# A change to a kernel

A Trainium2 kernel in raw Bass. Each change is traced through the code before it is run; then its result is given, and at the end why.

## The inputs

From the reference program:

~~~python
D_MODEL = 1024
BATCH = 1
SEQ = 512
DEPTH = 2
HEAD_DIM = 64
GROUP_HEADS = 4
GROUP_WIDTH = GROUP_HEADS * HEAD_DIM
N_GROUPS = 4
MIX_WIDTH = N_GROUPS * GROUP_WIDTH
BLOCK = 128
NEG_INF = -1e30
FOX_H = GROUP_HEADS
FOX_BIAS_INIT = 3.0
MLA_H = GROUP_HEADS
MLA_Q_RANK = D_MODEL // 4
MLA_KV_RANK = D_MODEL // 8
MLA_NOPE = HEAD_DIM
MLA_ROPE = HEAD_DIM // 2
MLA_V = HEAD_DIM
ROPE_THETA = 10000.0
SB_H = GROUP_HEADS
SWA_H = GROUP_HEADS
SWA_KV_H = 2
WINDOW = 128
D_FF = ((8 * D_MODEL + 767) // 768) * 256
ALPHA = (2.0 * DEPTH) ** 0.25
BETA = (8.0 * DEPTH) ** -0.25
SPLIT_SIZES = (
    FOX_H * HEAD_DIM, FOX_H * HEAD_DIM, FOX_H * HEAD_DIM, FOX_H,
    MLA_Q_RANK, MLA_KV_RANK, MLA_ROPE,
    SB_H * HEAD_DIM, SB_H * HEAD_DIM, SB_H * HEAD_DIM,
    SWA_H * HEAD_DIM, SWA_KV_H * HEAD_DIM, SWA_KV_H * HEAD_DIM,
)
IN_WIDTH = sum(SPLIT_SIZES)
MIX_WIDTH_2 = D_MODEL
DA_WIDTH = MIX_WIDTH_2 // 2
SC_WIDTH = MIX_WIDTH_2 // 4
DA_HEAD_DIM = 64
Q_BLOCK = 128
def setup_inputs(seed=0):
    out = dict(first_inputs(seed))
    for name, value in second_inputs(seed + 1).items():
        if name != "x":
            out[name + "_2"] = value
    return out
def setup_inputs(seed=0):
    import zlib
    import numpy as np
    out = dict(_drawn_inputs(seed))
    spreads = {}
    factors = {'fox_b_f': 26.392,
     'mla_g_q': 8.0,
     'mla_g_kv': 4.183,
     'swa_sinks': 3.68,
     'mix_g': 2.832,
     'ffn1_norm_2': 4.28,
     'lam_k1_2': 5.857,
     'lam_k2_2': 8.0,
     'subln_gain_2': 20.45,
     'lru_conv_b_2': 13.626,
     'lru_ba_2': 170.939,
     'lru_bx_2': 64.0,
     'ffn2_norm_2': 6.345,
     'final_norm_2': 21.102,
     'mix_norm_2': 3.077,
     'lru_wa_2': 3.109}
    for name, (base, spread) in spreads.items():
        noise = np.random.default_rng([zlib.crc32(name.encode()), seed]).standard_normal(out[name].shape)
        drawn = base * np.exp(spread * noise) if base else spread * noise
        out[name] = __import__('jax').numpy.asarray(drawn.astype(out[name].dtype))
    for name, factor in factors.items():
        out[name] = (out[name] * factor).astype(out[name].dtype)
    return out
~~~

## The kernel

This version passes the check below. Parts that the changes do not touch are left out, as marked.

~~~python
from contextlib import ExitStack, contextmanager
import math
import numpy as np
import concourse.bass as bass
from concourse import mybir
F32 = mybir.dt.float32
F32R = mybir.dt.float32r
ALU = mybir.AluOpType
ACT = mybir.ActivationFunctionType
AX = mybir.AxisListType
P = 128
D = 1024
S = 512
DEPTH = 2
HD = 64
DC = D // P
# ... lines 17 to 20 left out
ALPHA = (2.0 * DEPTH) ** 0.25
# ... lines 22 to 33 left out
C2 = dict(ffn1=0, mix=8, ffn2=16, sc_w=24, lru_w=30, lru_b=38, ba=40, bx=42, lam=44, subln=46,
          final=47, lq1=55, lk1=56, lq2=57, lk2=58)
# ... lines 36 to 41 left out
LN_HALVED = dict(ln1=DC - 2, ln2=DC - 1)
LN_LAG = 3
LN_SOURCE = dict(ln1=("wo",), ln2=("ffn", "down"))
def ln_parts(tag):
    first = LN_HALVED[tag]
    return [(c, None) for c in range(first)] + [(c, s) for s in range(2) for c in range(first, DC)]
def ln_key(tag, c, s, *name):
    return (*(name or LN_SOURCE[tag]), c) + (() if c < LN_HALVED[tag] else (s,))
# ... lines 50 to 78 left out
def diff_filler_ended(n):
    return next((key for key, _, end in DIFF_FILLERS if end == n), None)
# ... lines 81 to 97 left out
def filler_ended(n):
    return next((key for key, _, end in FILLERS if end == n), None)
# ... lines 100 to 135 left out
class Signal:
# ... lines 137 to 158 left out
    def done(self, key, n=1):
        key = self.here(key)
        assert key not in self.events, (self.name, key)
        self.total += n
        self.events[key] = [self.total, {}]
        self.open[-1].append(key)
        self.counts.found[self.name] = self.events
        return self.sem, n
# ... lines 167 to 169 left out
    def count(self, found, rounds=None):
        value, loops = self.counts.known[self.name][found]
        here = {name: i for name, _, i in self.counts.loops}
# ... lines 173 to 175 left out
    def after(self, key, rounds=None):
# ... lines 177 to 184 left out
    def slot(self, key, depth):
# ... lines 186 to 188 left out
        assert all(each % depth == 0 for each, _ in loops.values()), (self.name, key, loops)
        return (value - self.credit - 1) % depth
def build(nc, t, known):
    counts = Counts(known)
    loop = counts.loop
    with ExitStack() as ctx:
        def sb(name, shape, dt=F32):
            return ctx.enter_context(nc.sbuf_tensor(name, shape, dt))
        def overlay(*entries):
            with ExitStack() as scope:
                return [scope.enter_context(nc.sbuf_tensor(*entry)) for entry in entries]
        counts.signals = []
        def signal(name, credit=0):
            s = Signal(counts, ctx.enter_context(nc.semaphore(name)), name, credit)
            counts.signals.append(s)
            return s
        resid = sb("resid", [P, DC, S])
        raw = sb("raw", [P, SLOTS, UNIT])
        w_hi = sb("w_hi", [P, SLOTS, UNIT], F32R)
        w_lo = sb("w_lo", [P, SLOTS, UNIT], F32R)
        ident = sb("ident", [P, P])
        ident_r = sb("ident_r", [P, P], F32R)
        mask_r = sb("mask_r", [P, P], F32R)
        strict_r = sb("strict_r", [P, P], F32R)
        ones = sb("ones", [P, P])
        zero = sb("zero", [P, 2])
        par1 = sb("par1", [P, N1])
        par2 = sb("par2", [P, N2 + 2])
        small = sb("small", [P, 128])
        cum = sb("cum", [4, S])
# ... lines 219 to 226 stand in the diff
        sb("place_of_factors", [P, 5 * S])
        work = sb("work", [P, 4, S])
        xn_hi, xn_lo = overlay(("xn_hi", [P, DC, S], F32R), ("xn_lo", [P, DC, S], F32R))
        sb("place_of_xn", [P, 2 * DC * S])
        h_hi, h_lo = overlay(("h_hi", [P, FC, S], F32R), ("h_lo", [P, FC, S], F32R))
        (qmix, fox_k, fox_v, sb_k, sw_v, swa_k, mla_q, mla_k, mla_v, alibi, cq, rope,
         lat_hi, lat_lo) = overlay(
            ("qmix", [P, DC, S], F32), ("fox_k", [P, 2, S], F32), ("fox_v", [P, TT, 256], F32),
            ("sb_k", [P, 2, S], F32), ("sw_v", [P, TT, 384], F32), ("swa_k", [P, S], F32),
            ("mla_q", [P, 4, S], F32), ("mla_k", [P, 4, S], F32), ("mla_v", [P, TT, 256], F32),
            ("alibi", [P, 4, 256], F32R), ("cq", [P, 3, S], F32), ("rope", [P, 4, S], F32),
            ("lat_hi", [P, 3, S], F32R), ("lat_lo", [P, 3, S], F32R))
        _, probs, probs_t = overlay(("kept_through_attention", [P, 30, S], F32), ("probs", [P, 8, S], F32),
                                    ("probs_t", [P, 2, turned_at(TT), P], F32))
        group_squares = fox_k
        mix2, mix_hi, mix_lo_place, probs2, probs2_t, t5_hi, gate_i = overlay(
            ("mix2", [P, DC, S], F32), ("mix_hi", [P, DC, S], F32R), ("mix_lo", [P, DC, S], F32R),
            ("probs2", [P, 8, S], F32), ("probs2_t", [P, 2, turned_at(TT), P], F32), ("t5_hi", [P, 8, 256], F32R),
            ("gate_i", [P, 2, S], F32))
        _, da_k, mix_hi_late, da_v, _, sc_c, factor_squared, lru_x, lru_g, xr, gate_r, _, _, mix_lo_heads = overlay(
# ... lines 247 to 255 left out
        bucket_of, rel, rel_far, rel_rows, rel_hi, rel_lo, bucket_r, _, t5_row = overlay(
# ... lines 257 to 259 left out
        sb("place_of_h", [P, 2 * FC * S])
        bank_a = [ctx.enter_context(nc.psum_tensor(f"bank_a{i}", [P, S], F32)) for i in range(2)]
        bank_v = [ctx.enter_context(nc.psum_tensor(f"bank_v{i}", [P, S], F32)) for i in range(2)]
        bank_s = [ctx.enter_context(nc.psum_tensor(f"bank_s{i}", [P, S], F32)) for i in range(4)]
        stat_bank = bank_s[3]
        out_in_scores = bank_s[1]
        def first_place(c, s):
            return ln_square[:, c % 2, HALVES[(c // 2) % 2 if s else 0]]
        def factor_banks(s):
            return bank_s[1 + s], bank_s[0 if s else 3]
        def final_column(tile):
            return (bank_s[3], bank_s[3], bank_s[1], bank_s[2])[tile][:, tile % 2:tile % 2 + 1]
        def final_factor(s):
            return bank_s[3 if s else 0][:, HALVES[0]]
        def mix_row_bank(g):
            return bank_s[0] if g == 2 else bank_s[3]
# ... lines 276 to 307 left out
        centered = signal("centered")
# ... lines 309 to 314 left out
        dve_step = signal("dve_step")
        def row_bank(h):
            return bank_s[s_read.slot(("diff", 3, TT - 1, h % 2), 4)]
        def early_end_bank(c):
            return bank_s[s_read.slot(("diff", 3, TT - 2, c), 4)]
# ... lines 320 to 323 left out
        def _(sp):
            for kind, n in HEAD:
                if kind == "x":
                    sp.dma_start(resid[:, n, :], t["x"][:, n, :]).then_inc(*x_in[n].done("x", 16))
# ... lines 328 to 334 left out
            for s, cut in enumerate(HALVES):
                for c in range(0, DC, 2):
                    sp.wait_ge(*scaled.after(("final", c + 1, s)))
                    sp.dma_start(t["out"][:, c:c + 2, cut], resid[:, c:c + 2, cut]).then_inc(*out_done.done(("out", c, s), 16))
            sp.wait_ge(*out_done.after(("out", DC - 2, 1)))
        @block.gpsimd
        def _(pool):
# ... lines 342 to 345 left out
            pool.memset(ones[:, :], 1.0).then_inc(*fills.done("ones"))
            pool.wait_ge(*fills.after("ones"))
            with loop(pool, "stream", UNITS // SLOTS - 1):
                for u in range(SLOTS):
                    pool.wait_ge(*raw_in[u].after("unit"))
                    pool.wait_ge(w_used.sem, w_split.before(("unit", u))[1])
                    pool.tensor_tensor(zero[:, 1:2], zero[:, 0:1], zero[:, 0:1], ALU.add)
# ... lines 353 to 357 left out
        def _(pe):
# ... lines 359 to 364 left out
            def s_banks(keys):
                pe.wait_ge(*s_read.before(keys[-1]))
                return [bank_s[s_read.slot(key, 4)] for key in keys]
# ... lines 368 to 370 left out
            def mm3(out, lhs_hi, lhs_lo, rhs_hi, rhs_lo, first, last):
                pe.matmul(out, lhs_hi, rhs_hi, start=first, stop=False)
                pe.matmul(out, lhs_hi, rhs_lo, start=False, stop=False)
                return pe.matmul(out, lhs_lo, rhs_hi, start=False, stop=last)
# ... lines 375 to 402 left out
                            mm.then_inc(*sums.done((tag, tile)))
                    mm.then_inc(*w_used.done((tag, "unit", n)))
            def token_sums(key, source, n=0, bank=stat_bank):
                for tile in range(TT):
                    mm = pe.matmul(bank[:, n + tile:n + tile + 1], source[:, tile * P:(tile + 1) * P],
                                   ones[:, 0:1], start=True, stop=True, skip_group_check=True)
                mm.then_inc(*sums.done(key))
            def to_rows(out, column, tiles=TT):
                for t in range(tiles):
                    ins = pe.transpose(out[:, t * P:(t + 1) * P], small[:, column + t:column + t + 1].to_broadcast([P, P]),
                                       ident[:, :])
                return ins
            def spread(tag, groups=1):
                pe.wait_ge(*factor_ready.after(tag))
                for g in range(groups):
                    to_rows(bank_s[g], g * TT).then_inc(*sums.done((tag, "spread", g)))
            def square_sums(tag, wait=None, source=work[:, 2, :]):
                pe.wait_ge(*(wait or added.after((tag, DC - 1))))
                token_sums((tag, "sum"), source)
            def early_sums(tag, ready, source):
                pe.wait_ge(*ready)
# ... lines 424 to 434 stand in the diff
                    of_sums.append((resid[:, c, :], v_read.after(ln_key(tag, c, s))))
                    of_squares.append((ln_square[:, c % 2, :], squared.after(ln_key(tag, c, s, tag))))
                for n, sources in enumerate((of_sums, of_squares)):
                    for _, ready in sources:
                        pe.wait_ge(*ready)
                    for t in range(2):
                        column = bank_s[0][:, 4 * s + 2 * n + t:4 * s + 2 * n + t + 1]
                        tile = slice((2 * s + t) * P, (2 * s + t + 1) * P)
                        for k, (source, _) in enumerate(sources):
                            mm = pe.matmul(column, source[:, tile], ones[:, 0:1], start=k == 0, stop=k == len(sources) - 1,
                                           skip_group_check=True)
                mm.then_inc(*sums.done((tag, "stats", s)))
            def ln_spread(tag, s):
                for n, name in enumerate(("rstd", "offset")):
                    pe.wait_ge(*factor_ready.after((tag, name, s)))
                    to_rows(factor_banks(s)[n][:, HALVES[1]], 16 * s + 10 + 2 * n, 2).then_inc(*sums.done((tag, name, s)))
            def out_chunks(bank, c, ks):
                u = w_used.slot(("wo", c), SLOTS)
                for k in ks:
                    if c == 0 or k < OUTS_IN_STREAM:
                        pe.wait_ge(*x_lo.after(("mixnorm", k)))
                    mm = mm3(bank[:, :], *w_tile(u, k), xn_hi[:, k, :], xn_lo[:, k, :], k == 0, k == DC - 1)
                return mm
            def project_out(tag):
# ... lines 459 to 465 left out
                banks[1] = v_bank(("wo", 1))
                chunks(1, range(0, 4))
                chunks(0, range(4, 6))
                chunks(1, range(4, 6))
                mix_row(3)
                chunks(2, range(OUTS_IN_STREAM, 6))
                for c in range(OPEN_OUTS):
                    chunks(c, range(6, 8)).then_inc(*w_used.done(("wo", c)))
                for c in range(OPEN_OUTS, DC - 2):
                    u = unit(("wo", c))
                    b = v_bank(("wo", c))
                    for k in range(DC):
                        if c == OPEN_OUTS and k == 4:
                            ln_shift_sum(tag)
                        mm = mm3(b[:, :], *w_tile(u, k), xn_hi[:, k, :], xn_lo[:, k, :], k == 0, k == DC - 1)
                    mm.then_inc(*w_used.done(("wo", c)))
                used = [unit(("wo", c)) for c in (DC - 2, DC - 1)]
                for s, cut in enumerate(HALVES):
                    for c, u in zip((DC - 2, DC - 1), used):
                        b = v_bank(("wo", c, s))
# ... lines 486 to 492 stand in the diff
            def project_halves(pairs, wait, lag, stats=None, spread_factors=None):
                units, banks = {}, {}
                for s, cut in enumerate(HALVES):
                    for n in range(DC + (len(pairs) - 1) * lag):
                        for p, pair in enumerate(pairs):
                            c = n - p * lag
                            if not 0 <= c < DC:
                                continue
                            if p == 0:
                                pe.wait_ge(*wait(c, s))
                            for key, bank in pair:
                                if key not in units:
                                    units[key], banks[key] = unit(key), bank(key)
                                mm = mm3(banks[key][:, cut], *w_tile(units[key], c), xn_hi[:, c, cut], xn_lo[:, c, cut],
                                         c == 0, c == DC - 1)
                                if s == 1 and c == DC - 1:
                                    mm.then_inc(*w_used.done(key))
                        if stats and s == 0 and n == 4:
                            stats()
                        if spread_factors and s == 0 and n == 7:
                            spread_factors()
            def final_sums(s, opened, closed):
                for tile in (2, 3, 0, 1):
                    column, rows = final_column(tile), slice(tile * P, (tile + 1) * P)
                    if tile // 2 in opened:
                        pe.matmul(column, work[:, 2, rows], ones[:, 0:1], start=True, stop=False, skip_group_check=True)
                    if tile // 2 in closed:
                        mm = pe.matmul(column, work[:, (DC - 1) % 2, rows], ones[:, 0:1], start=False, stop=True,
                                       skip_group_check=True)
                mm.then_inc(*sums.done(("final", "sum", s)))
            def final_spread(s):
                pe.wait_ge(*factor_ready.after(("final", s)))
                to_rows(final_factor(s), 32 + 2 * s, 2).then_inc(*sums.done(("final", "spread", s)))
            def down(tag, norm=None, done=1):
                for c in range(DC):
                    halves = HALVES if norm and c == DC - 1 else (slice(0, S),)
                    for s, cut in enumerate(halves):
                        key = (tag, "down", c, s) if len(halves) > 1 else (tag, "down", c)
                        b = v_bank(key)
                        for f in range(FC):
                            i = c * FC + f
                            if i % 8 == 0 and s == 0:
                                unit((tag, "wd", i // 8))
                            u = w_used.slot((tag, "wd", i // 8), SLOTS)
                            if c == 0 and f < 2 * done:
                                pe.wait_ge(*x_lo.after((tag, f"h{f // 2}", f % 2)))
                            elif c == 0:
                                pe.wait_ge(*x_lo.after((tag, "h", f % 2), f // 2 - done))
                            mm = mm3(b[:, cut], *w_tile(u, i % 8), h_hi[:, f, cut], h_lo[:, f, cut], f == 0, f == FC - 1)
                            if i % 8 == 7 and s == len(halves) - 1:
# ... lines 543 to 551 stand in the diff
                                pe.wait_ge(*squared.after(("final", DC - 1, 0)))
                                final_sums(0, (0, 1), (0,))
                            if s == 1 and f == 12 and norm == "final":
                                final_spread(0)
                    if norm and norm != "final" and c == 2:
                        ln_shift_sum(norm)
            def ffn_rest(tag, done=1):
                with loop(pe, tag, FC // 2 - done):
                    for k in range(2):
                        project((tag, "gate", k), a_bank)
                        project((tag, "up", k), v_bank)
            def ffn(tag, split, stats, norm=None):
                project((tag, "gate0", 0), a_bank, split)
                project((tag, "up0", 0), v_bank, inside={3: lambda: square_sums(*stats)})
                project((tag, "gate0", 1), a_bank, inside={2: lambda: spread(stats[0])})
                project((tag, "up0", 1), v_bank)
                ffn_rest(tag)
                down(tag, norm)
            def ffn_halves(tag):
                def first_sums():
                    with counts.within("layer1", DEPTH - 1):
                        ready = added.after(("first", DC - 1, 1))
                    square_sums("rms1", ready, ln_sum[:, :])
# ... lines 575 to 582 left out
            def bias_table():
# ... lines 584 to 586 left out
                for n in range(6):
                    b = bank_s[n] if n < 4 else a_bank(("t5", n))
# ... lines 589 to 648 left out
            def swa_scores(pair, i):
                lo, n, cut = max(i - 1, 0) * P, (i + 1) * P, slice(i * P, (i + 1) * P)
                for h, b in pair:
                    pe.matmul(b[:, n - lo:n - lo + 1], ones[0:1, :], par1[0:1, C1["sink"] + h:C1["sink"] + h + 1],
# ... lines 653 to 838 left out
            pe.wait_ge(*fills.after("ones"))
# ... lines 840 to 887 left out
            for l in counts.laps("layer2"):
# ... lines 889 to 898 left out
                pe.matmul(stat_bank[:, 8:10], ones[0:HD, :], small[0:HD, 64:66], start=True, stop=True,
# ... lines 900 to 921 left out
                ffn("ffn2", is_split("rms3"), ("rms3", None), "final" if l == DEPTH - 1 else None)
            with counts.within("layer2", DEPTH - 1):
                pe.wait_ge(*squared.after(("final", DC - 1, 1)))
# ... lines 925 to 927 left out
        def _(act):
# ... lines 929 to 943 left out
            def apply_norm(tag, groups, per, dest):
                for c in range(groups * per):
                    last = c % per == per - 1
                    act.wait_ge(*(scaled if last else value).after((tag, c)))
# ... lines 948 to 955 left out
            def gained(tag, column, ready):
                for c in range(DC):
                    ready(c)
                    act.activation(xn_hi[:, c, :], resid[:, c, :], ACT.Copy, scale=par2[:, column + c:column + c + 1]
# ... lines 960 to 962 left out
                    square((tag, c), resid[:, c, :], work[:, c % 2, :])
            def final_norm():
                for c in range(DC - 1):
                    act.wait_ge(*v_read.after(("ffn2", "down", c)))
                    if c >= 2:
                        act.wait_ge(*added.after(("final", max(c - 2, 1))))
                    square(("final", c), resid[:, c, :], work[:, c % 2, :])
                act.wait_ge(*added.after(("final", DC - 3)))
                act.activation(small[:, 30:31], ones[:, 0:1], ACT.Sqrt).then_inc(*act_step.done(("final", "root_table")))
                for s, cut in enumerate(HALVES):
                    act.wait_ge(*v_read.after(("ffn2", "down", DC - 1, s)))
                    square(("final", DC - 1, s), resid[:, DC - 1, cut], work[:, (DC - 1) % 2, cut])
                    act.wait_ge(*dve_step.after(("final", "var", s)))
                    act.activation(small[:, 16 + 2 * s:18 + 2 * s], small[:, 2 * s:2 * s + 2], ACT.Sqrt
                                   ).then_inc(*rooted.done(("final", s)))
            def first_square(c, s):
# ... lines 979 to 983 left out
                square(("first", c, s), resid[:, c, HALVES[s]], first_place(c, s))
            def norm_ln(tag, columns, last=False):
                g, b = (C1[x] for x in columns)
                def square_of(c, s):
                    act.wait_ge(*(centered.after((tag, c)) if c < 2 else v_read.after(ln_key(tag, c, s))))
# ... lines 989 to 992 left out
                    square(ln_key(tag, c, s, tag), resid[:, c, ln_cut(s)], ln_square[:, c % 2, ln_cut(s)])
# ... lines 994 to 997 left out
                def apply(s, at):
                    cut = HALVES[s]
                    for c in range(DC):
                        gain, bias = par1[:, g + c:g + c + 1], par1[:, b + c:b + c + 1]
                        hi_gain, hi_bias = (small[:, 64 + c:65 + c], small[:, 72 + c:73 + c]) if last else (gain, bias)
                        act.wait_ge(*scaled.after((tag, c, s)))
                        act.activation(xn_hi[:, c, cut], resid[:, c, cut], ACT.Identity, scale=hi_gain, bias=hi_bias
                                       ).then_inc(*x_hi.done((tag, c, s)))
                        act.activation(resid[:, c, cut], resid[:, c, cut], ACT.Identity, scale=gain, bias=bias
# ... lines 1007 to 1009 left out
                act.activation(small[:, 30:31], ones[:, 0:1], ACT.Sqrt).then_inc(*act_step.done((tag, "root_table")))
# ... lines 1011 to 1014 left out
                if last:
                    act.wait_ge(*dve_step.after((tag, "gained")))
                late = LN_HALVED[tag] < DC - 1
                apply(0, {0: lambda: square_of(DC - 2, 1) if late else None, 2: lambda: square_of(DC - 1, 1),
                          7: lambda: factors(1)})
                if last:
# ... lines 1021 to 1056 left out
            def exp_item(key, slot, n, item):
                act.wait_ge(*row_max.after(key))
                b = bank_s[s_read.slot(key, 4)]
# ... lines 1060 to 1081 left out
            def stick_item(n):
                tag, p, i = item_at(n)
                w = (i + 1) * P
                for k, h in enumerate(PAIRS["stick"][p]):
                    key = ("stick", h, i)
                    b = bank_s[s_read.slot(key, 4)]
# ... lines 1088 to 1090 left out
                    if item_at(n - 2)[0] == "stick":
                        _, q, j = item_at(n - 2)
# ... lines 1093 to 1144 left out
            for kind, n in HEAD:
                if kind == "x":
                    act.wait_ge(*x_in[n].after("x"))
                    split_hi_half("in1", n, 0, resid[:, n, HALVES[0]])
# ... lines 1149 to 1151 left out
            for c in range(DC):
                split_hi_half("in1", c, 1, resid[:, c, HALVES[1]])
# ... lines 1154 to 1158 left out
            for l in counts.laps("layer1"):
# ... lines 1160 to 1181 left out
                act.activation(f[:, 1, :], f[:, 1, :], ACT.Ln, bias=ones[0:4, 0:1]).then_inc(*act_step.done("f_ln"))
# ... lines 1183 to 1312 left out
        def _(dve):
            def v_bank(key):
                return bank_v[v_read.slot(key, 2)]
            def step(ins, key):
                ins.then_inc(*dve_step.done(key))
                dve.wait_ge(*dve_step.after(key))
# ... lines 1319 to 1322 left out
            def split_lo_half(tag, c, s):
                dve.wait_ge(*x_hi.after((tag, c, s)))
                dve.tensor_tensor(xn_lo[:, c, HALVES[s]], resid[:, c, HALVES[s]], xn_hi[:, c, HALVES[s]].bitcast(F32),
                                  ALU.subtract).then_inc(*x_lo.done((tag, c, s)))
            def inverse_root(tag, groups, n, eps, source=stat_bank):
                dve.tensor_scalar(small[:, 0:groups * TT], source[:, 0:groups * TT], 1.0 / n, eps,
                                  ALU.mult, ALU.add).then_inc(*dve_step.done((tag, "var")))
                inverse(tag, groups)
            def add_pair(key, a, b):
                dve.tensor_tensor(a, a, b, ALU.add).then_inc(*added.done(key))
# ... lines 1333 to 1335 left out
            def apply_norm(tag, groups, per, source, par, hi, lo):
                total = groups * per
                for c in range(total + 1):
                    if c < total:
                        g, last = c // per, c % per == per - 1
# ... lines 1341 to 1344 left out
                        dve.scalar_tensor_tensor(out=work[:, c % 4, :], in0=source(c), scalar=par(c), in1=bank_s[g][:, :],
                                                 op0=ALU.mult, op1=ALU.mult
                                                 ).then_inc(*(scaled if last else value).done((tag, c)))
                    if c:
                        split_lo(tag, c - 1, work[:, (c - 1) % 4, :], hi, lo)
            def accumulate(tag, c, out, chunk, ready=None):
                if c:
# ... lines 1352 to 1355 left out
                    dve.tensor_tensor(out, chunk(0) if c == 1 else out, chunk(c), ALU.add).then_inc(*added.done((tag, c)))
            def sum_squares(tag, c):
                accumulate(tag, c, work[:, 2, :], lambda c: work[:, c % 2, :], squared.after((tag, c)))
            def factor(tag):
                dve.wait_ge(*sums.after((tag, "sum")))
                inverse_root(tag, 1, D, 1e-6)
                dve.wait_ge(*sums.after((tag, "spread", 0)))
                step(dve.tensor_copy(scale_by[:, :], bank_s[0][:, :]), (tag, "factor"))
            def gained_lo(tag, column, c):
                dve.wait_ge(*x_hi.after((tag, c)))
                dve.scalar_tensor_tensor(out=xn_lo[:, c, :], in0=resid[:, c, :], scalar=par2[:, column + c:column + c + 1],
                                         in1=xn_hi[:, c, :].bitcast(F32), op0=ALU.mult, op1=ALU.subtract
                                         ).then_inc(*x_lo.done((tag, c)))
                sum_squares(tag, c)
            def times_factor(out, signalled, ready, source=None):
                dve.wait_ge(*ready)
                dve.tensor_tensor(out, out if source is None else source, scale_by[:, :], ALU.mult).then_inc(*signalled)
            def col(par, table, name, c=0):
                return par[:, table[name] + c:table[name] + c + 1]
            def first_add(c, s):
                dve.wait_ge(*squared.after(("first", c, s)))
                if c > 1:
                    dve.wait_ge(*added.after(("first", c - 1, s)))
                dve.tensor_tensor(ln_sum[:, HALVES[s]], first_place(0, s) if c == 1 else ln_sum[:, HALVES[s]],
                                  first_place(c, s), ALU.add).then_inc(*added.done(("first", c, s)))
            def norm_ln(tag, ready, last=False):
# ... lines 1382 to 1388 stand in the diff
                    dve.wait_ge(*ready(c, s))
                    dve.wait_ge(*dve_step.after((tag, "base", c)))
                    dve.tensor_tensor(resid[:, c, cut], resid[:, c, cut], out_bank(c, s)[:, cut], ALU.add
                                      ).then_inc(*v_read.done(ln_key(tag, c, s)))
                def add_sum(c, s):
                    cut = ln_cut(s)
                    dve.wait_ge(*v_read.after(ln_key(tag, c, s)))
                    if c > 3:
                        dve.wait_ge(*added.after(ln_key(tag, c - 1, s, tag, "sum")))
                    dve.tensor_tensor(ln_sum[:, cut], (resid[:, 2, :] if c == 3 else ln_sum[:, :])[:, cut],
                                      resid[:, c, cut], ALU.add).then_inc(*added.done(ln_key(tag, c, s, tag, "sum")))
                def add_square(c, s):
                    cut = ln_cut(s)
                    dve.wait_ge(*squared.after(ln_key(tag, c, s, tag)))
                    if c > 1:
                        dve.wait_ge(*added.after(ln_key(tag, c - 1, s, tag, "squares")))
                    dve.tensor_tensor(ln_squares[:, cut], (ln_square[:, 0, :] if c == 1 else ln_squares[:, :])[:, cut],
                                      ln_square[:, c % 2, cut], ALU.add
                                      ).then_inc(*added.done(ln_key(tag, c, s, tag, "squares")))
                def variance(s):
                    mean, less, var = (small[:, 16 * s + n:16 * s + n + 2] for n in (0, 4, 6))
                    total, squares = (bank_s[0][:, 4 * s + n:4 * s + n + 2] for n in (0, 2))
# ... lines 1411 to 1414 left out
                    dve.scalar_tensor_tensor(out=var, in0=squares, scalar=1.0 / D, in1=less, op0=ALU.mult, op1=ALU.add
                                             ).then_inc(*dve_step.done((tag, "var", s)))
                def factors(s):
                    root, rstd, offset = (small[:, 16 * s + n:16 * s + n + 2] for n in (8, 10, 12))
                    total = bank_s[0][:, 4 * s:4 * s + 2]
# ... lines 1420 to 1424 left out
                def split_lo_gained(c, s):
                    dve.wait_ge(*x_hi.after((tag, c, s)))
                    dve.scalar_tensor_tensor(out=xn_lo[:, c, HALVES[s]], in0=resid[:, c, HALVES[s]],
                                             scalar=col(par2, C2, "ffn1", c), in1=xn_hi[:, c, HALVES[s]].bitcast(F32),
                                             op0=ALU.mult, op1=ALU.subtract).then_inc(*x_lo.done((tag, c, s)))
                def apply(s, at):
                    cut, (rstd, offset) = HALVES[s], factor_banks(s)
                    dve.wait_ge(*sums.after((tag, "rstd", s)))
                    for n in range(DC + 2):
                        if n < DC:
                            dve.tensor_tensor(resid[:, n, cut], resid[:, n, cut], rstd[:, HALVES[1]], ALU.mult
                                              ).then_inc(*dve_step.done((tag, "times", n, s)))
                        if 1 <= n <= DC:
                            if n == 1:
                                dve.wait_ge(*sums.after((tag, "offset", s)))
                            dve.wait_ge(*dve_step.after((tag, "times", n - 1, s)))
                            dve.tensor_tensor(resid[:, n - 1, cut], resid[:, n - 1, cut], offset[:, HALVES[1]], ALU.add
                                              ).then_inc(*scaled.done((tag, n - 1, s)))
                        if n >= 2:
                            dve.wait_ge(*affine.after((tag, n - 2, s)))
                            (split_lo_gained if last else lambda c, s: split_lo_half(tag, c, s))(n - 2, s)
                        if n in at:
                            at[n]()
                if last:
                    dve.tensor_tensor(small[:, 64:72], par1[:, C1["ln2_g"]:C1["ln2_g"] + DC],
# ... lines 1450 to 1455 stand in the diff
                                             op0=ALU.mult, op1=ALU.add).then_inc(*v_read.done(ln_key(tag, c, None)))
# ... lines 1457 to 1467 stand in the diff
                    if c > 2:
                        evict(c, s)
                    if c < DC - 1:
                        base(c + 1)
                    if 3 <= c < DC - 1:
                        add_sum(c, s)
                    if s is None or c == DC - 2:
# ... lines 1475 to 1480 stand in the diff
                          8: lambda: variance(1), 9: lambda: factors(1)})
                if last:
                    for c in range(1, DC):
                        first_add(c, 0)
                apply(1, {})
            def ffn(tag):
                def hidden(k, at, gate, up, h):
                    dve.wait_ge(*a_read.after((tag, gate, k)))
                    dve.wait_ge(*w_used.after((tag, up, k)))
                    dve.tensor_tensor(work[:, 2 + k, :], work[:, k, :], v_bank((tag, up, k))[:, :], ALU.mult
                                      ).then_inc(*v_read.done((tag, up, k)))
                    hidden_lo(tag, k, at, h)
                for k in range(2):
                    hidden(k, slice(k, k + 1), "gate0", "up0", "h0")
                with loop(dve, tag, FC // 2 - 1) as i:
                    for k in range(2):
                        hidden(k, bass.ds(i * 2 + (2 + k), 1), "gate", "up", "h")
            def hidden_lo(tag, k, at, h):
                dve.wait_ge(*x_hi.after((tag, h, k)))
                dve.tensor_tensor(h_lo[:, at, :], work[:, 2 + k:3 + k, :], h_hi[:, at, :].bitcast(F32),
# ... lines 1501 to 1525 left out
            def down(tag, after_chunk):
                for c in range(DC):
                    key = (tag, "down", c)
                    dve.wait_ge(*down_ready(tag, c))
                    dve.scalar_tensor_tensor(out=resid[:, c, :], in0=v_bank(key)[:, :], scalar=0.5,
                                             in1=resid[:, c, :], op0=ALU.mult, op1=ALU.add).then_inc(*v_read.done(key))
                    after_chunk(c)
            def final_norm():
                def add_half(key, cut, ready):
                    dve.wait_ge(*ready)
                    dve.scalar_tensor_tensor(out=resid[:, key[2], cut], in0=v_bank(key)[:, cut], scalar=0.5,
                                             in1=resid[:, key[2], cut], op0=ALU.mult, op1=ALU.add).then_inc(*v_read.done(key))
                for c in range(DC - 1):
                    add_half(("ffn2", "down", c), slice(0, S), down_ready("ffn2", c))
                    accumulate("final", c, work[:, 2, :], lambda c: work[:, c % 2, :], squared.after(("final", c)))
                for s, cut in enumerate(HALVES):
                    key = ("ffn2", "down", DC - 1, s)
                    add_half(key, cut, down_ready("ffn2", DC - 1) if s else sums.after(key))
                    dve.wait_ge(*sums.after(("final", "sum", s)))
                    for tile in (2 * s, 2 * s + 1):
                        ins = dve.tensor_scalar(small[:, tile:tile + 1], final_column(tile), 1.0 / D, 1e-6, ALU.mult, ALU.add)
                    ins.then_inc(*dve_step.done(("final", "var", s)))
                    dve.wait_ge(*rooted.after(("final", s)))
                    dve.reciprocal(small[:, 32 + 2 * s:34 + 2 * s], small[:, 16 + 2 * s:18 + 2 * s]
                                   ).then_inc(*factor_ready.done(("final", s)))
                    dve.wait_ge(*sums.after(("final", "spread", s)))
                    for c in range(DC):
                        dve.scalar_tensor_tensor(out=resid[:, c, cut], in0=resid[:, c, cut], scalar=col(par2, C2, "final", c),
                                                 in1=final_factor(s), op0=ALU.mult, op1=ALU.mult
                                                 ).then_inc(*scaled.done(("final", c, s)))
# ... lines 1556 to 1561 left out
            def largest(n):
                tag, p, i = item_at(n)
                width = min(i + 1, 2) * P + 1 if tag == "swa" else (i + 1) * P
                for k, h in enumerate(PAIRS[tag][p]):
# ... lines 1566 to 1568 left out
                    dve.tensor_reduce(small[:, at:at + 1], bank_s[s_read.slot(key, 4)][:, 0:width], AX.X, ALU.max, negate=True
# ... lines 1570 to 1581 left out
            def break_stick(n):
                tag, p, i = item_at(n)
                w = (i + 1) * P
                for k, h in enumerate(PAIRS["stick"][p]):
# ... lines 1586 to 1588 left out
                    step(dve.tensor_tensor_scan(tail[:, 0:w][:, ::-1], work[:, at % 4, 0:w][:, ::-1],
                                                zero[:, 0:1].to_broadcast([P, w]), 1.0, ALU.mult, ALU.add),
# ... lines 1591 to 1606 left out
            def attention():
                for n in range(len(STREAM) + TURN_LAG + 2):
# ... lines 1609 to 1614 left out
                    if n == 2:
                        for h in range(4):
                            dve.tensor_tensor(mla_q[64:96, h, :], mla_q[64:96, h, :], work[64:96, h, :], ALU.add
# ... lines 1618 to 1635 left out
            def mix_variance(g, groups, ready):
                cols = slice(g * TT, (g + groups) * TT)
                dve.wait_ge(*ready)
                dve.tensor_scalar(small[:, cols], small[:, cols], 1.0 / 256, 1e-6, ALU.mult, ALU.add
# ... lines 1640 to 1678 left out
            dve.wait_ge(*fills.after("ones"))
# ... lines 1680 to 1692 left out
            for l in counts.laps("layer1"):
# ... lines 1694 to 1696 left out
                for r in (0, 64):
                    dve.tensor_copy(aug_k[r:r + 4, :], ones[r:r + 4, 0:1].to_broadcast([4, S]))
                    dve.tensor_copy(aug_q[r + 32:r + 36, :, :], one_hot)
                if l == 0:
                    rows_flat = t5_row[:, :, :].rearrange("p m w -> p (m w)")
                    for n in range(4):
                        dve.wait_ge(*sums.after(("t5", n)))
                        dve.tensor_copy(rows_flat[:, n * S:(n + 1) * S], bank_s[n][:, :]).then_inc(*dve_step.done(("t5", n)))
# ... lines 1705 to 1707 left out
                dve.tensor_scalar(work[0:4, 0, :], b[0:4, :], par1[0:4, C1["b_f"]:C1["b_f"] + 1], None, ALU.add
# ... lines 1709 to 1714 left out
                step(dve.tensor_tensor(work[64:96, 2, :], work[64:96, 2, :], work[64:96, 3, :], ALU.add), "kr_sum")
# ... lines 1716 to 1721 left out
                dve.tensor_scalar(small[:, 0:TT], stat_bank[:, 0:TT], 1.0 / 256, 1e-6, ALU.mult, ALU.add)
                dve.tensor_scalar(small[:, TT:2 * TT], stat_bank[:, TT:2 * TT], 1.0 / P, 1e-6, ALU.mult, ALU.add
# ... lines 1724 to 1729 left out
                step(dve.tensor_tensor_scan(cum[0:4, :], work[0:4, 0, :], work[0:4, 2, :], 0.0,
                                            ALU.mult, ALU.add), "cum")
                step(dve.tensor_copy(as_r(work[0:4, 2, :]), cum[0:4, :]), "cum_hi")
                keep(("fk", 1), w_used, fox_k[:, 1, :])
                for n, column in enumerate((C1["g_q"], C1["g_q"] + 1, C1["g_kv"])):
                    dve.wait_ge(*sums.after(("lat", "spread", n // 2)))
                    dve.scalar_tensor_tensor(out=cq[:, n, :], in0=cq[:, n, :], scalar=par1[:, column:column + 1],
                                             in1=bank_s[n // 2][:, :], op0=ALU.mult, op1=ALU.mult
# ... lines 1738 to 1740 left out
                step(dve.tensor_tensor(work[0:4, 3, :], cum[0:4, :], work[0:4, 2, :], ALU.subtract), "cum_lo")
# ... lines 1742 to 1784 left out
            for l in counts.laps("layer2"):
# ... lines 1786 to 1804 left out
                for c in range(2):
# ... lines 1806 to 1808 left out
                    step(dve.tensor_scalar(xr[:, c, :], lru_x[:, c, :], w(3), col(par2, C2, "lru_b", c),
                                           ALU.mult, ALU.add), ("lconv", c, 0))
                    for d in (1, 2, 3):
                        ins = dve.scalar_tensor_tensor(out=xr[:, c, d:S], in0=lru_x[:, c, 0:S - d], scalar=w(3 - d),
                                                       in1=xr[:, c, d:S], op0=ALU.mult, op1=ALU.add)
# ... lines 1814 to 1817 left out
                step(dve.tensor_scalar(s, e, 2.0, None, ALU.add), "sp0")
# ... lines 1819 to 1822 left out
                for k in (11, 9, 7, 5, 3):
                    step(dve.scalar_tensor_tensor(out=p, in0=p, scalar=1.0 / k, in1=s2, op0=ALU.add, op1=ALU.mult), ("sp", k))
                step(dve.scalar_tensor_tensor(out=p, in0=p, scalar=1.0, in1=s, op0=ALU.add, op1=ALU.mult), "sp5")
                step(dve.tensor_scalar(s, par2[:, C2["lam"]:C2["lam"] + 2], -1.0, 0.0, ALU.mult, ALU.max), "sp6")
                step(dve.scalar_tensor_tensor(out=s, in0=p, scalar=2.0, in1=s, op0=ALU.mult, op1=ALU.add), "sp7")
# ... lines 1828 to 1842 left out
                for c in range(2):
                    dve.wait_ge(*act_step.after(("tanh", c)))
                    step(dve.tensor_scalar(lru_x[:, c, :], gate_r[:, c, :], 1.0, None, ALU.add), ("t1", c))
# ... lines 1846 to 1849 left out
                for c in range(2):
# ... lines 1851 to 1855 left out
                    step(dve.tensor_tensor_scan(lru_x[:, c, :], lru_a[:, c, :], xr[:, c, :], 0.0, ALU.mult, ALU.add),
# ... lines 1857 to 1862 left out
                def short_conv(c, ahead_of_taps=lambda: None):
# ... lines 1864 to 1867 left out
                    for d in (1, 2):
                        step(dve.scalar_tensor_tensor(out=mix2[:, 4 + c, d:S], in0=sc_x[:, c, 0:S - d], scalar=w(2 - d),
                                                      in1=mix2[:, 4 + c, d:S], op0=ALU.mult, op1=ALU.add), ("conv", c, d))
# ... lines 1871 to 1885 left out
                def head_variance(first, n):
                    cols = slice(first * TT, (first + n) * TT)
                    dve.wait_ge(*a_read.after(("subln", first + n - 1)))
                    dve.tensor_scalar(small[:, cols], small[:, cols], 1.0 / P, 1e-5, ALU.mult, ALU.add
# ... lines 1890 to 1916 left out
                for n in range(len(heads) + 1):
                    if diff_filler_ended(n):
                        keep_diff_filler(diff_filler_ended(n))
                    if n < len(heads):
                        h, i = heads[n]
                        for m in range(2):
                            key, k = ("diff", h, i, m), 32 + 2 * (n % 8) + m
                            dve.wait_ge(*scores_ready.after(key))
                            dve.tensor_reduce(small[:, k:k + 1], bank_s[s_read.slot(key, 4)][:, 0:(i + 1) * P],
                                              AX.X, ALU.max, negate=True).then_inc(*row_max.done(key))
                    if 1 <= n <= len(heads):
# ... lines 1928 to 1935 left out
                        dve.scalar_tensor_tensor(out=probs2[:, slot, 0:w], in0=probs2[:, slot + 1, 0:w],
                                                 scalar=small[:, 97 + k:98 + k], in1=probs2[:, slot, 0:w],
                                                 op0=ALU.mult, op1=ALU.add).then_inc(*probs_ready.done(("diff", h, i)))
# ... lines 1939 to 1956 left out
                for c in range(DC + 1):
                    if c < DC:
                        dve.wait_ge(*w_used.after(("wout", c)))
                        b = early_end_bank(c) if c < 2 else v_bank(("wout", c))
                        dve.tensor_tensor(resid[:, c, :], resid[:, c, :], b[:, :], ALU.add
# ... lines 1962 to 2029 left out
def _parameters(a):
# ... lines 2031 to 2034 left out
    for l in range(DEPTH):
# ... lines 2036 to 2054 left out
        put(par2, C2["final"], a["final_norm_2"])
# ... lines 2056 to 2115 left out
~~~

## The check

Each version is built for the chip and then run in the instruction-level simulator with its race detector on. The run must end, and the outputs must be finite and agree with the reference within bounds. A version can fail by a data race, a semaphore race, a deadlock, NaN or inf, wrong values, a read of memory that it has not written, or a refusal by the build. The simulator fills memory that was never written with NaN and refuses most reads of bytes that still belong to an earlier tile. The race detector takes semaphore waits and drains, with what follows from them, as order. Queue order serves between TensorE's matmuls and transposes, except in the row-tile case below; on another engine it does not order a compute instruction's write after an earlier compute instruction's read, whatever the distance. It also counts as data races, when nothing orders them, two engines on one PSUM bank and 32-partition quadrant, reads included; two matmuls from different row tiles of one tiling mode into one bank and quadrant; and two Pool instructions in which different Q7 cores both read or both write the same 16 partitions, the cores being counted from each operand's start partition. A wait on an engine's compute instruction covers its earlier compute instructions. Most reads of SBUF or PSUM bytes last written under another tensor's name are refused, padding included.

## Change 1, to the kernel above

~~~diff
--- before.py
+++ after.py
@@ -219,8 +219,8 @@
         eps_column = sb("eps_column", [P, 8])
         scale_by, = overlay(("scale_by", [P, S], F32))
         aug_k, aug_q = overlay(("aug_k", [P, S], F32R), ("aug_q", [P, 4, S], F32R))
-        ln_shift, ln_sum, ln_squares, ln_square = overlay(
-            ("ln_shift", [P, S], F32), ("ln_sum", [P, S], F32), ("ln_squares", [P, S], F32),
+        shift_weights, _, ln_sum, ln_squares, ln_square = overlay(
+            ("shift_weights", [P, P], F32), ("ahead_of_sums", [P, S - P], F32), ("ln_sum", [P, S], F32), ("ln_squares", [P, S], F32),
             ("ln_square", [P, 2, S], F32))
         tails, = overlay(("tails", [P, 4, S], F32))
         _, t5_lo = overlay(("factor_kept", [P, S], F32), ("t5_lo", [P, 8, 256], F32R))
@@ -424,11 +424,11 @@
                 token_sums((tag, "sum"), source, 0, a_bank(tag))
             def ln_shift_sum(tag):
                 pe.wait_ge(*added.after((tag, "first")))
-                pe.matmul(bank_s[0][:, :], ones[:, :], work[:, 3, :], start=True, stop=True
+                pe.matmul(bank_s[0][:, :], shift_weights[:, :], work[:, 3, :], start=True, stop=True
                           ).then_inc(*sums.done((tag, "shift")))
             def ln_stats(tag, s):
-                late = tuple(c for c in (DC - 2, DC - 1) if s and c >= LN_HALVED[tag]) or (DC - 1,)
-                last = late[0] - 1
+                late = range(LN_HALVED[tag], DC) if s else ()
+                last = LN_HALVED[tag] - 1 if s else DC - 1
                 of_sums = [(ln_sum, added.after(ln_key(tag, last, s, tag, "sum")))]
                 of_squares = [(ln_squares, added.after(ln_key(tag, last, s, tag, "squares")))]
                 for c in late:
@@ -486,7 +486,7 @@
                         for k in range(DC):
                             if s == 1 and c == DC - 2 and k == 4:
                                 ln_stats(tag, 0)
-                            if s == 1 and c == DC - 1 and k == 1:
+                            if s == 1 and c == DC - 1 and k == 0:
                                 ln_spread(tag, 0)
                             mm = mm3(b[:, cut], *w_tile(u, k), xn_hi[:, k, cut], xn_lo[:, k, cut], k == 0, k == DC - 1)
                         mm.then_inc(*(w_used.done(("wo", c)) if s else sums.done(("wo", c, s))))
@@ -543,9 +543,9 @@
                                 mm.then_inc(*w_used.done((tag, "wd", i // 8)))
                             elif f == FC - 1:
                                 mm.then_inc(*sums.done(key))
-                            if s == 1 and f == 3 and norm != "final":
+                            if s == 1 and f == 4 and norm != "final":
                                 ln_stats(norm, 0)
-                            if s == 1 and f == 9 and norm != "final":
+                            if s == 1 and f == 8 and norm != "final":
                                 ln_spread(norm, 0)
                             if s == 1 and f == 4 and norm == "final":
                                 pe.wait_ge(*added.after(("final", DC - 2)))
@@ -1382,7 +1382,7 @@
                 def out_bank(c, s):
                     return out_in_scores if (tag, c) == ("ln1", 2) else v_bank(ln_key(tag, c, s))
                 def base(c):
-                    dve.scalar_tensor_tensor(out=resid[:, c, :], in0=resid[:, c, :], scalar=ALPHA, in1=ln_shift[:, :],
+                    dve.scalar_tensor_tensor(out=resid[:, c, :], in0=resid[:, c, :], scalar=ALPHA, in1=bank_s[0][:, :],
                                              op0=ALU.mult, op1=ALU.add).then_inc(*dve_step.done((tag, "base", c)))
                 def evict(c, s):
                     cut = ln_cut(s)
@@ -1450,6 +1450,7 @@
                                       par2[:, C2["ffn1"]:C2["ffn1"] + DC], ALU.mult)
                     dve.tensor_tensor(small[:, 72:80], par1[:, C1["ln2_b"]:C1["ln2_b"] + DC],
                                       par2[:, C2["ffn1"]:C2["ffn1"] + DC], ALU.mult).then_inc(*dve_step.done((tag, "gained")))
+                dve.memset(shift_weights[:, :], -1.0 / (2 * P)).then_inc(*dve_step.done((tag, "shift_weights")))
                 for c in range(2):
                     dve.wait_ge(*ready(c, None))
                     dve.scalar_tensor_tensor(out=resid[:, c, :], in0=resid[:, c, :], scalar=ALPHA, in1=out_bank(c, None)[:, :],
@@ -1457,11 +1458,10 @@
                 dve.wait_ge(*v_read.after(ln_key(tag, 1, None)))
                 dve.tensor_tensor(work[:, 3, :], resid[:, 0, :], resid[:, 1, :], ALU.add).then_inc(*added.done((tag, "first")))
                 dve.wait_ge(*sums.after((tag, "shift")))
-                step(dve.tensor_scalar(ln_shift[:, :], bank_s[0][:, :], -1.0 / (2 * P), None, ALU.mult), (tag, "shift"))
                 base(2)
                 evict(2, None)
                 for c in range(2):
-                    dve.tensor_tensor(resid[:, c, :], resid[:, c, :], ln_shift[:, :], ALU.add).then_inc(*centered.done((tag, c)))
+                    dve.tensor_tensor(resid[:, c, :], resid[:, c, :], bank_s[0][:, :], ALU.add).then_inc(*centered.done((tag, c)))
                 late = LN_HALVED[tag] < DC - 1
                 early = ln_parts(tag).index((DC - 1, 0)) + 1
                 for c, s in ln_parts(tag)[2:early]:
@@ -1475,6 +1475,8 @@
                         add_square(c - 1, None)
                     if c == DC - 1:
                         add_square(DC - 2, 0 if late else None)
+                        add_sum(DC - 1, 0)
+                        add_square(DC - 1, 0)
                 variance(0)
                 factors(0)
                 apply(0, {1: lambda: evict(DC - 2, 1) if late else None, 3: lambda: evict(DC - 1, 1),
~~~

### Trace

1. The hunks in order.
 - Allocation: `ln_shift` [P,512] becomes `shift_weights` [P,128] plus an unnamed [P,384]. `ln_sum`, `ln_squares` and `ln_square` keep their offsets.
 - `ln_shift_sum`: stationary operand `ones` becomes `shift_weights`, output `bank_s[0]`.
 - `ln_stats`: s=0 reads only accumulated sums through chunk 7; s=1 takes `range(LN_HALVED[tag], DC)` as separate chunks.
 - `project_out`: `ln_spread(tag, 0)` moves from k=1 to k=0 of chunk 7, second half.
 - `down`: stats move from f=3 to f=4, spread from f=9 to f=8.
 - `base`: addend becomes `bank_s[0]`.
 - DVE `norm_ln`: a memset of `shift_weights` is added, the `(tag, "shift")` step goes, centering reads `bank_s[0]`, and `add_sum(DC - 1, 0)` and `add_square(DC - 1, 0)` are added.

2. Allocation. 128 + 384 = 512 fp32, so the region stays 512+512+512+1024 = 2560 words, equal to `place_of_factors` at 5*512. The later names do not move. `shift_weights` shares words 0..127 with `scale_by`, `aug_k` and `tails`. Space closes.

3. Are `shift_weights` bytes written under that name before PE reads them? The memset runs in every `norm_ln` before `added.done((tag, "first"))`, on the same engine. PE does `pe.wait_ge(*added.after((tag, "first")))` before the matmul. A wait on an engine's compute instruction covers its earlier compute instructions, so the memset is covered. Between memset and matmul DVE writes only `resid[:, 0..1]` and `work[:, 3]`. No other name takes those bytes on the printed lines, so the read is good for both tags and both layers.

4. Does the memset overwrite bytes still being read? The old `ln_shift` write came after a wait on `sums` shift; the memset comes earlier, so that cover is gone. For ln1 the preceding tenants are `aug_k`, read by PE in score matmuls, and `tails`. DVE's `largest` waits on scores, and the mix norm then waits on results built from the finished heads: `split_lo` waits on `x_hi`. The end of the attention code is left out, but the printed dependence runs scores, probabilities, outputs, mix norm, `norm_ln`. For ln2, the earlier reader is the ln1 shift matmul, and DVE waited on `sums.after(("ln1", "shift"))`. This closes on dependence for ln2, and for ln1 subject to the omitted lines.

5. Values and legality. The weight is -1/256, a power of two. The product is -(sum over 128 partitions of resid0+resid1)/256, the same as the removed `tensor_scalar` gave. The stationary operand is F32 [128,128], moving F32 [128,512], output 512 fp32 = 2 KiB, one bank. `base` has `in0=resid` in SBUF and `in1=bank_s[0]` in PSUM. The Trainium skill's PSUM page allows a VectorE instruction at most one PSUM tensor input; `base` and the centering add have exactly one each. Legal.

6. What did the removed step order? It waited for DVE's earlier work, including the first add, which reads `resid[:, 0]` and `resid[:, 1]`. The centering writes those. Now `dve.wait_ge(*sums.after((tag, "shift")))` remains; PE's signal follows PE's wait on `added` first, which is that very add. So its reads finished before centering. `base(2)` and `evict(2)` are tied by `dve_step.after((tag, "base", c))`. The write-after-read closes.

7. `bank_s[0]` is now live until `base(7)`. Does PE touch it meanwhile? After `ln_shift_sum` in `project_out` the outputs go to `v_bank` until `ln_stats(tag, 0)`, which writes columns 0..3. DVE trips for ln1: c=2 issues base(3); c=5 issues base(6); (6,0) issues base(7); (7,0) issues none, then `add_sum(7,0)` and `add_square(7,0)`. `ln_stats(tag, 0)` waits on `(tag,"sum",7,0)`, later in DVE's queue than base(7) and both centering adds. So every DVE read of the shift completes before PE writes the bank. For ln2, parts are 0..6, (7,0), (7,1): c=6 issues base(7), the same conclusion. No ACT access to this bank is printed in that span.

8. Keys and sums. ln1: `LN_HALVED`=6. s=0: `late=()`, `last=7`, keys (…,7,0) now exist through the added calls. `add_sum(7,0)` waits for (6,0), done at c=6. `add_square(7,0)` waits for squares (6,0), done just before it. s=1: late 6,7, last 5, key (…,5) unhalved; half 1 of the accumulators stops at chunk 5, so 6 and 7 come separately. ln2: s=0 waits on 6 then 7; s=1 late 7, last 6. Each chunk counts once per half in the squares, and each chunk from 2 on once per half in the sums.

9. Could the added waits form a cycle? `add_square(7,0)` needs ACT's square of (7,0), which needs `evict(7,0)`. That needs `sums.done(("wo",7,0))`, issued in PE's first half pass, before `ln_stats(tag,0)` at s=1, c=6, k=4. The (7,0) square reuses `ln_square[:,1]` after square 5, added at c=6. PE needs bank slots of (6,0) and (7,0), both evicted before `variance(0)`. `ln_spread` at k=0 needs `factor_ready`, from DVE and ACT only, after stats(0), which was issued earlier. `evict(6,1)` needs PE's completed (6,1), also ahead of it. In `down`, stats at f=4 and spread at f=8 lie in the second half, after the first half's signal. No cycle.

10. Later overwrites. `ln_square[:,1]` half 0 was read by PE and is now read by DVE. The ACT `first_square` reuse follows ACT's wait on the variance of half 0, which DVE issues after that add and after PE stats. `apply(0)` rewrites `resid[:,7]` half 0, read by `add_sum(7,0)`; its wait on `sums` rstd follows PE's wait chain through `added`. Spread targets are `bank_s[1]` and `bank_s[3]`; ln1's use of `bank_s[1]` by chunk 2 was evicted before stats. Stats(1) still waits on (7,1) squares, after `factors(0)` read columns 0..3. These close.

11. Weighing. No printed line breaks. The riskiest new access is DVE reading the shift out of `bank_s[0]` up to `base(7)`, closed by `ln_stats` waiting on `added.after(ln_key(tag, last, s, tag, "sum"))` with last=7. The remaining doubt is the early memset over `aug_k` and `tails`, whose last readers are partly omitted. The forecast is a pass.

Verdict before the run: it passes the check (chance of passing: 85 in 100).

### Result

The version passed the check. It also gave the right result on a Trainium2 chip.

## Why change 1 passed

A near version read memory that it had not written, or went out of bounds:

~~~text
RuntimeError: Attempt to read data for sbuf tensor eps_column (id: 22) accessed memory that's potentially conflicting with
  - shift_weights (line 199, 
~~~

From that version to this one:

~~~diff
--- before.py
+++ after.py
@@ -216,11 +216,10 @@
         par2 = sb("par2", [P, N2 + 2])
         small = sb("small", [P, 128])
-        cum, shift_weights = overlay(("cum", [4, S], F32), ("shift_weights", [P, P], F32))
-        sb("place_of_cum", [P, S])
+        cum = sb("cum", [4, S])
         eps_column = sb("eps_column", [P, 8])
         scale_by, = overlay(("scale_by", [P, S], F32))
         aug_k, aug_q = overlay(("aug_k", [P, S], F32R), ("aug_q", [P, 4, S], F32R))
-        _, ln_sum, ln_squares, ln_square = overlay(
-            ("ahead_of_sums", [P, S], F32), ("ln_sum", [P, S], F32), ("ln_squares", [P, S], F32),
+        shift_weights, _, ln_sum, ln_squares, ln_square = overlay(
+            ("shift_weights", [P, P], F32), ("ahead_of_sums", [P, S - P], F32), ("ln_sum", [P, S], F32), ("ln_squares", [P, S], F32),
             ("ln_square", [P, 2, S], F32))
         tails, = overlay(("tails", [P, 4, S], F32))
~~~

The most fragile point is where the new `shift_weights` bytes lie and who else claims them. `overlay` enters its entries one after another in a single `ExitStack` and frees them together, so the entries lie side by side; a later `sb("place_of_…")` must cover their whole sum.

In the near version `cum` takes 512 fp32 words and `shift_weights` 128, in all 640, while `sb("place_of_cum", [P, S])` reserves 512. `eps_column`, 8 words, is then placed at words 512..519, inside `shift_weights` at 512..639. The memset there makes those bytes last written under another name, and the message names exactly this pair.

In the passing version 128 + (512 − 128) + 512 + 512 + 1024 = 2560 words, and `sb("place_of_factors", [P, 5 * S])` holds 2560. `cum = sb("cum", [4, S])` owns its place, so `eps_column` follows it with nothing overlapping.

The bytes are written under their own name before PE reads them: `dve.memset(shift_weights[:, :], -1.0 / (2 * P))` precedes the add signalling `(tag, "first")`, and `ln_shift_sum` waits on that. The check's rules cover earlier compute instructions of the signalling engine when its compute instruction is waited for.

The deciding rule, that most reads of SBUF or PSUM bytes last written under another name are refused, comes from the check and the message; the layout comes from the code.

The trace in hindsight. The forecast was right. Step 2 decided it: 512 + 512 + 512 + 1024 = 2560 words against 5*512, so no neighbour is covered. Step 3 adds the writer, and steps 7 and 9 close `bank_s[0]` and the added waits. Step 10 is too wide in two places: `bank_s[1]` and `bank_s[3]` are the spread targets of half 0 only, since `factor_banks(1)` gives `bank_s[2]` and `bank_s[0]`, and on the printed lines `variance(0)` reads columns 0..3 while `factors(0)` takes only columns 0..1. Neither changes the forecast, because the spread of half 1 waits on `factor_ready.after((tag, name, s))` with s=1, long after `base(7)` last read the shift. 

Step 4 left the ln1 memset over `aug_k` and `tails` on omitted attention lines; step 10's ACT wait before `first_square` also rests on left-out lines. The pass settles both for the simulator and its race detector; the chip run shows a right result only.

To carry over. When a new buffer joins an overlay, add up all entries of that call side by side and compare the sum with the placeholder that reserves the bytes, then find the write under the new name before its first read.
